# A change to a kernel

A Trainium2 kernel in raw Bass. Each change is traced through the code before it is run; then its result is given, and at the end why.

## The inputs

From the reference program:

~~~python
D_MODEL = 1024
BATCH = 1
SEQ = 512
DEPTH = 2
N_MEM = 256
N_MIXERS = 2
N_GLA = (DEPTH + 1) // 2
N_CONV = DEPTH // 2
GLA_HEADS = 4
GLA_DK = 128
GLA_DV = 256
GLA_QK = GLA_HEADS * GLA_DK
GLA_V = GLA_HEADS * GLA_DV
GLA_GATE_RANK = 16
GLA_GATE_NORM = 16.0
GLA_CHUNK = 64
CONV_CH = D_MODEL
CONV_WIDTH = 31
MEM_HEADS = 4
MEM_DH = 128
MEM_W = MEM_HEADS * MEM_DH
D_FF = 2816
ALPHA = (2 * DEPTH) ** 0.25
BETA = (8 * DEPTH) ** -0.25
LN_EPS = 1e-5
RMS_EPS = 1e-6
GLA_IN = 2 * GLA_QK + 2 * GLA_V + GLA_GATE_RANK + MEM_W
GLA_OUT_IN = GLA_V + MEM_W
CONV_IN = 2 * CONV_CH + MEM_W
CONV_OUT_IN = CONV_CH + MEM_W
kernel_name = "hybrid_gla_conformer_deepnorm_memory"
_drawn_inputs = setup_inputs
def setup_inputs(seed: int = 0) -> dict:
    key = jax.random.key(seed)
    ks = jax.random.split(key, 20)
    nrm = lambda k, shape, s: jax.random.normal(k, shape, jnp.float32) * s
    return {
        "x": nrm(ks[0], (BATCH, SEQ, D_MODEL), 1.0),
        "mem": nrm(ks[1], (BATCH, N_MEM, D_MODEL), 1.0),
        "ln_g": 1.0 + nrm(ks[2], (DEPTH, 3, D_MODEL), 0.01),
        "ln_b": nrm(ks[3], (DEPTH, 3, D_MODEL), 0.01),
        "ffn1_w_gu": nrm(ks[4], (DEPTH, D_MODEL, 2 * D_FF), D_MODEL ** -0.5),
        "ffn1_w_down": nrm(ks[5], (DEPTH, D_FF, D_MODEL), BETA * D_FF ** -0.5),
        "ffn2_w_gu": nrm(ks[6], (DEPTH, D_MODEL, 2 * D_FF), D_MODEL ** -0.5),
        "ffn2_w_down": nrm(ks[7], (DEPTH, D_FF, D_MODEL), BETA * D_FF ** -0.5),
        "mem_w_kv": nrm(ks[8], (DEPTH, D_MODEL, 2 * MEM_W), D_MODEL ** -0.5),
        "gla_w_in": nrm(ks[9], (N_GLA, D_MODEL, GLA_IN), D_MODEL ** -0.5),
        "gla_w_gate2": nrm(ks[10], (N_GLA, GLA_GATE_RANK, GLA_QK), GLA_GATE_RANK ** -0.5),
        "gla_b_gate": nrm(ks[11], (N_GLA, GLA_QK), 0.01),
        "gla_g_onorm": 1.0 + nrm(ks[12], (N_GLA, GLA_DV), 0.01),
        "gla_w_out": nrm(ks[13], (N_GLA, GLA_OUT_IN, D_MODEL), BETA * GLA_OUT_IN ** -0.5),
        "conv_w_in": nrm(ks[14], (N_CONV, D_MODEL, CONV_IN), D_MODEL ** -0.5),
        "conv_w_dw": nrm(ks[15], (N_CONV, CONV_WIDTH, CONV_CH), CONV_WIDTH ** -0.5),
        "conv_b_dw": nrm(ks[16], (N_CONV, CONV_CH), 0.01),
        "conv_ln_g": 1.0 + nrm(ks[17], (N_CONV, CONV_CH), 0.01),
        "conv_ln_b": nrm(ks[18], (N_CONV, CONV_CH), 0.01),
        "conv_w_out": nrm(ks[19], (N_CONV, CONV_OUT_IN, D_MODEL), BETA * CONV_OUT_IN ** -0.5),
    }
def setup_inputs(seed=0):
    import zlib
    import numpy as np
    out = dict(_drawn_inputs(seed))
    spreads = {}
    factors = {'gla_w_gate2': 3.108,
     'gla_b_gate': 24.252,
     'gla_g_onorm': 55.629,
     'conv_b_dw': 8.0,
     'conv_ln_g': 53.668,
     'conv_ln_b': 54.165,
     'mem': 3.328,
     'mem_w_kv': 3.24}
    for name, (base, spread) in spreads.items():
        noise = np.random.default_rng([zlib.crc32(name.encode()), seed]).standard_normal(out[name].shape)
        drawn = base * np.exp(spread * noise) if base else spread * noise
        out[name] = __import__('jax').numpy.asarray(drawn.astype(out[name].dtype))
    for name, factor in factors.items():
        out[name] = (out[name] * factor).astype(out[name].dtype)
    return out
~~~

## The kernel

This version passes the check below. Parts that the changes do not touch are left out, as marked.

~~~python
from contextlib import ExitStack
import concourse.bass as bass
from concourse import mybir
ALU = mybir.AluOpType
ACT = mybir.ActivationFunctionType
F32 = mybir.dt.float32
F32R = mybir.dt.float32r
I32 = mybir.dt.int32
AX_X = mybir.AxisListType.X
P = 128
SEQ = 512
D = 1024
DK = D // P
TB = SEQ // P
# ... lines 15 to 18 left out
HEADS = 4
# ... lines 20 to 23 left out
WIDTH = 31
PAD = WIDTH - 1
# ... lines 26 to 29 left out
GATE_NORM = 16.0
# ... lines 31 to 34 left out
ROW_G, ROW_B = 0, DEPTH * 3 * DK
ROW_BDW = 2 * ROW_B
# ... lines 37 to 39 left out
ROWS = ROW_ONORM + 2
KV_N = 0
N_FFN = FK + 16
FFN_N = [8, 70, 108, 168]
GLA_N, GLA_OUT_N = 46, 62
CONV_N, CONV_OUT_N = 146, 160
DIAG_N = CONV_N + 10
# ... lines 47 to 55 stand in the diff
LN_ROW = {0: 0, 1: 1, 2: 2, 3: 3, 5: 4, 6: 5}
HALVED = [6, 4, 6, 6, DK, 4, 6]
UNIT = [0, 2, 4, 6, 8, 9, 11]
# ... lines 59 to 61 left out
Y_BASE = before(HALVED)
ACC_BASE = before([d - 1 for d in HALVED])
# ... lines 64 to 66 left out
OUT_BANKS = [(0, 1), (2, 3), ((0, 1, 2, 3), (0, 1, 2, 3))]
# ... lines 68 to 73 left out
def x_base(ln, h=1):
    return DK * (UNIT[ln] + h + 1)
# ... lines 76 to 79 left out
RES_BASE = [0, 8, 24, 32, 40, 40, 56]
RES_PER = {0: 1, 1: 2, 2: 1, 3: 1, 5: 2, 6: 1}
# ... lines 82 to 88 stand in the diff
        def views(*specs):
            got = []
            with ExitStack() as part:
                for n, (name, shape, dt) in enumerate(specs):
                    got.append(part.enter_context(nc.sbuf_tensor(name, shape, dt)))
            return got
# ... lines 95 to 99 left out
        prm = sb("prm", [P, ROWS])
        w_dw = sb("w_dw", [P, DK * WIDTH])
        ident = sb("ident", [P, P])
        ones = sb("ones", [P, P])
# ... lines 104 to 106 left out
        xhi = sb("xhi", [P, DK, SEQ], F32R)
        xlo = sb("xlo", [P, DK, SEQ], F32R)
        u = sb("u", [P, DK, SEQ])
        raw = sb("raw", [P, 2, 8, 256])
        whi = sb("whi", [P, 2, 8, 256], F32R)
        wlo = sb("wlo", [P, 2, 8, 256], F32R)
        diag_tmp, = views(("diag_tmp", [P, 8, 2 * P], F32R))
        early_raw, early_hi, early_lo = views(
            ("early_raw", [P, 4, 256], F32), ("early_hi", [P, 4, 256], F32R), ("early_lo", [P, 4, 256], F32R))
        scratch = sb("scratch", [P, 9, SEQ])
# ... lines 117 to 122 stand in the diff
        row_max, neg_max, row_sum, inv_sum = (small[:, 4 * i:4 * i + 4] for i in range(4))
        xin, mem_in, mem_hi, mem_lo, kv_t, kv_v, rows_in, dw_in = views(
# ... lines 125 to 133 left out
        _, states, att0 = views(
            ("q_k", [P, 8, SEQ], F32), ("states", [P, 2, 7, 256], F32), ("att0", [P, TB, P], F32))
        a_spare_g, r_late, _, y_lo, y_hi = views(
            ("a_spare_g", [P, 2, 8, 256], F32R), ("r_late", [P, 8, SEQ], F32), ("mo_qm", [P, 12, SEQ], F32),
            ("y_lo", [P, 8, SEQ], F32R), ("y_hi", [P, 8, SEQ], F32R))
        conv_in, _, qm_c, mo_hi_c, mo_lo_c, kv_c, pp_c, c_lo, cin_hi, cin_lo = views(
            ("conv_in", [P, DK, PAD + SEQ], F32), ("align_c", [P, SEQ - DK * PAD % SEQ], F32), ("qm_c", [P, HEADS, SEQ], F32),
            ("mo_hi_c", [P, HEADS, SEQ], F32R), ("mo_lo_c", [P, HEADS, SEQ], F32R),
            ("kv_c", [P, 2048], F32), ("pp_c", [P, 2048], F32), ("c_lo", [P, DK, SEQ], F32R),
            ("cin_hi", [P, 2, PAD + SEQ], F32R), ("cin_lo", [P, 2, PAD + SEQ], F32R))
# ... lines 144 to 149 stand in the diff
            return qm_g[:, k, :] if k < 4 else r_late[:, k, :]
        R_BANK = [(2, 3), (2, 3), (2, 3), (0, 1)]
# ... lines 152 to 158 left out
        pp_of = [uflat[:, 2048:4096], pp_c[:, :]]
        qm_of = [qm_g, qm_c]
        mo_hi_of, mo_lo_of = [mo_hi_g, mo_hi_c], [mo_lo_g, mo_lo_c]
        bank = [ctx.enter_context(nc.psum_tensor(f"bank{i}", [P, SEQ], F32)) for i in range(8)]
# ... lines 163 to 165 left out
        def mean_at(ln):
            return bank[6][:, :] if HALVED[ln] == DK else bank[5][:, HALF:SEQ]
# ... lines 168 to 170 left out
        raw_loaded = [sem("raw_loaded0"), sem("raw_loaded1")]
        hi_ready, lo_ready, w_used = sem("hi_ready"), sem("lo_ready"), sem("w_used")
# ... lines 173 to 178 left out
        y_even, y_evac, res_done, u0_ready, u_acc, q_acc, sq_done = (
            sem(n) for n in ("y_even", "y_evac", "res_done", "u0_ready", "u_acc", "q_acc", "sq_done"))
        shift_mm, shift_ready, stats_mm, stat_step, var_ready, rs_ready, rstd_diag, mean_mm, rstd_mm = (
# ... lines 182 to 184 left out
        centred, normed, affine_done, x_hi_ready, x_ready = (
            sem(n) for n in ("centred", "normed", "affine_done", "x_hi_ready", "x_ready"))
        gla_evac, z_mm, gate_act, gate_in, gate_chain, exps, prods = (
            sem(n) for n in ("gla_evac", "z_mm", "gate_act", "gate_in", "gate_chain",
                             "exps", "prods"))
        scores_mm, max_done, neg_max_done, p_exp, inv_done, p_norm, pt_mm, pt_evac, mo_mm, mo_hi_done, mo_done = (
            sem(n) for n in ("scores_mm", "max_done", "neg_max_done", "p_exp", "inv_done", "p_norm",
                             "pt_mm", "pt_evac", "mo_mm", "mo_hi_done", "mo_done"))
# ... lines 193 to 199 stand in the diff
        diag_built, diag_stored = sem("diag_built"), sem("diag_stored")
        diag_loaded = [sem("diag_loaded0"), sem("diag_loaded1")]
        early_loaded, early_hi_done, early_done, early_stored = (
            sem(n) for n in ("early_loaded", "early_hi_done", "early_done", "early_stored"))
        conv_lo_loaded = [sem("conv_lo_loaded0"), sem("conv_lo_loaded1")]
        conv_evac, glu_done, taps_done, conv_pad, tap_split, cin_hi_done, cin_done = (
            sem(n) for n in ("conv_evac", "glu_done", "taps_done", "conv_pad", "tap_split",
                             "cin_hi_done", "cin_done"))
# ... lines 208 to 210 left out
        def _(sp):
            def load(n, s, src, free=None):
                if not isinstance(n, int) or n >= 2:
                    if free is None:
                        sp.wait_ge(lo_ready, n - 1)
                    else:
                        sp.wait_ge(hi_ready, free)
                sp.dma_start(raw[:, s, 0:src.shape[1], 0:src.shape[2]], src).then_inc(raw_loaded[s], 16)
            def cols(w, c0, width=256):
                return w[:, :, bass.ds(c0, width)]
            def ffn(f):
# ... lines 222 to 225 left out
                if f == 0:
                    for i in range(FK // 2):
                        load(n0 + 2 * i, 0, cols(w_gu, i * 256))
                        load(n0 + 2 * i + 1, 1, cols(w_gu, i * 256 + FF))
                        if i < 2 * len(TAPS_K):
                            sp.wait_ge(diag_built, i + 1)
                            sp.dma_start(diag_dram[i // 2, i % 2], diag_tmp[:, :, :].bitcast(F32)).then_inc(diag_stored, 16)
                else:
                    def gate_and_up(i):
                        load(n0 + 2 * i, 0, cols(w_gu, i * 256))
                        load(n0 + 2 * i + 1, 1, cols(w_gu, i * 256 + FF))
# ... lines 237 to 243 stand in the diff
                        gate_and_up(0)
                        gate_and_up(1)
                        gate_and_up(2)
                        sp.wait_ge(x_ready, x_base((LN_GLA_OUT, LN_FFN[1])[f - 1]) + DK)
# ... lines 248 to 318 left out
            ffn(1)
# ... lines 320 to 337 stand in the diff
            out_proj(a["conv_w_out"][0], CONV_OUT_N, free=DIAG_N)
            ffn(3)
            to = out[0].rearrange("(b p) d -> p b d", p=P)
            for k in range(DK):
                sp.wait_ge(fin_act, k + 1)
# ... lines 343 to 351 left out
        def _(pool):
            def split_lo(n, s, kc=8, width=256, after_dve=False):
                pool.wait_ge(hi_ready, n + 1)
                if after_dve:
                    pool.wait_ge(lo_ready, n)
                nc.gpsimd.tensor_tensor(wlo[:, s, 0:kc, 0:width], raw[:, s, 0:kc, 0:width],
                                        whi[:, s, 0:kc, 0:width].bitcast(F32), ALU.subtract).then_inc(lo_ready, 1)
# ... lines 359 to 365 left out
            def lo_of(base, ks, tok, lo, hi):
                for k in ks:
                    pool.wait_ge(x_hi_ready, base + k + 1)
                    if base:
                        pool.wait_ge(affine_done, base - DK + k + 1)
                    nc.gpsimd.tensor_tensor(lo[:, k, tok], u[:, k, tok], hi[:, k, tok].bitcast(F32),
                                            ALU.subtract).then_inc(x_ready, 1)
# ... lines 373 to 429 left out
            norm(LN_FFN[1])
# ... lines 431 to 437 stand in the diff
            rsqrt(LN_FFN[3], 0)
            rsqrt(LN_FFN[3], 1)
        @block.scalar
        def _(act):
            def split_hi(turn, s, kc=8, width=256, late=False, used=None):
                n = 2 * turn + s
                if isinstance(n, int) and n >= N_CHUNKS:
# ... lines 445 to 453 stand in the diff
                t0 = FFN_N[f] // 2
                act.wait_ge(w_used, FFN_N[f] + 2 * i + 1)
# ... lines 456 to 470 left out
            def squares(ln, p):
                for t in range(2):
                    d = 2 * p + t
                    if d == 0:
                        act.wait_ge(u0_ready, ln + 1)
                    else:
                        act.wait_ge(y_evac, Y_BASE[ln] + d + 1)
                    if d >= 2:
                        act.wait_ge(q_acc, ACC_BASE[ln] + max(1, d - 2))
                    nc.scalar.activation(sq[t], u[:, d, :], ACT.Square).then_inc(sq_done, 1)
            def half_squares(ln, h, ds):
                tok = tokens(ln, h)
                for d in ds:
# ... lines 484 to 488 left out
                    nc.scalar.activation(sq[d % 2][:, tok], u[:, d, tok], ACT.Square).then_inc(sq_half, 1)
            def shift_copy(ln, b=4):
                act.wait_ge(shift_mm, ln + 1)
                nc.scalar.activation(shift, bank[b][:, :], ACT.Copy, scale=1.0 / P).then_inc(shift_ready, 1)
# ... lines 493 to 499 stand in the diff
                if p == 3:
# ... lines 501 to 510 left out
            def out_proj(ln, n0):
                t0 = n0 // 2
# ... lines 513 to 519 stand in the diff
                squares(ln, 0)
                split_hi(t0 + 3, 1, B_K, used=n0 + 4)
# ... lines 522 to 565 left out
            def exps_of(m, h):
                g = HEADS * m + h
                probs = pp_of[m][:, 0:1024].rearrange("p (b m) -> p b m", b=TB)
# ... lines 569 to 571 left out
                for b in range(TB):
# ... lines 573 to 578 stand in the diff
                act.wait_ge(pt_mm, 2 * g + 1)
                if g:
                    act.wait_ge(mo_mm, g)
                nc.scalar.copy(probs_t[:, 0, :], bank[6][:, :]).then_inc(pt_evac, 1)
# ... lines 583 to 712 left out
            for k in range(8):
# ... lines 714 to 719 left out
                nc.scalar.copy(y_hi[:, k, :], u[:, k, :]).then_inc(y_hi_done, 1)
# ... lines 721 to 723 left out
            t0 = CONV_N // 2
# ... lines 725 to 787 stand in the diff
            ln = LN_FFN[3]
# ... lines 789 to 803 left out
        def _(dve):
            def split_lo(n, s, kc=8, width=256):
                dve.wait_ge(hi_ready, n + 1)
                if not isinstance(n, int) or n:
                    dve.wait_ge(lo_ready, n)
                nc.vector.tensor_tensor(wlo[:, s, 0:kc, 0:width], raw[:, s, 0:kc, 0:width],
                                        whi[:, s, 0:kc, 0:width].bitcast(F32), ALU.subtract).then_inc(lo_ready, 1)
# ... lines 811 to 829 left out
            def add_sum(ln, d):
                dve.wait_ge(y_evac, Y_BASE[ln] + d + 1)
                if isinstance(d, int) and d == 1:
                    dve.wait_ge(u0_ready, ln + 1)
                    nc.vector.tensor_tensor(usum, u[:, 0, :], u[:, 1, :], ALU.add).then_inc(u_acc, 1)
                else:
                    dve.wait_ge(u_acc, ACC_BASE[ln] + d - 1)
                    nc.vector.tensor_tensor(usum, usum, blk(u, d), ALU.add).then_inc(u_acc, 1)
# ... lines 838 to 848 left out
            def scaled_x(ln, d):
                res = RES_BASE[ln] + RES_PER[ln] * d
                src = u if RES_PER[ln] == 1 else xlo[:, :, :].bitcast(F32)
                if d == 0:
                    nc.vector.tensor_scalar(u[:, 0, :], src[:, 0, :], ALPHA, None, ALU.mult).then_inc(res_done, 1)
                else:
                    nc.vector.scalar_tensor_tensor(out=u[:, d, :], in0=src[:, d, :], scalar=ALPHA, in1=shift,
                                                   op0=ALU.mult, op1=ALU.subtract).then_inc(res_done, 1)
                if RES_PER[ln] == 2:
# ... lines 858 to 871 stand in the diff
                    else:
                        dve.wait_ge(w_used, n_used)
                    nc.vector.scalar_tensor_tensor(out=u[:, d, :], in0=bank[banks[t]][:, :], scalar=coef, in1=u[:, d, :],
                                                   op0=ALU.mult, op1=ALU.add).then_inc(y_evac, 1)
# ... lines 876 to 925 left out
            def residual_ffn(f, ln, n0):
# ... lines 927 to 930 left out
                for p in range(4):
# ... lines 932 to 936 left out
                    if p < 3:
                        split_lo(n0 + 4 * p + 4, 0, DOWN_K[0])
# ... lines 939 to 945 stand in the diff
                    for d in (4, 6):
# ... lines 947 to 1000 left out
            def maxima(m, h):
                g = HEADS * m + h
                for j in range(2):
                    dve.wait_ge(scores_mm, 2 * g + j + 1)
                    nc.vector.tensor_reduce(row_max[:, 2 * j:2 * j + 2],
                                            bank[4 + j][:, :].rearrange("p (b m) -> p b m", b=2),
# ... lines 1007 to 1017 stand in the diff
                                            ALU.mult).then_inc(p_norm, 1)
# ... lines 1019 to 1025 left out
            def mo_lo_part(m, h):
                dve.wait_ge(mo_hi_done, HEADS * m + h + 1)
                nc.vector.tensor_tensor(mo_lo_of[m][:, h, :], bank[7][:, :], mo_hi_of[m][:, h, :].bitcast(F32),
                                        ALU.subtract).then_inc(mo_done, 1)
# ... lines 1030 to 1132 left out
            for h in range(HEADS):
# ... lines 1134 to 1142 left out
                for k in (2 * h, 2 * h + 1):
                    dve.wait_ge(y_hi_done, k + 1)
                    nc.vector.tensor_tensor(y_lo[:, k, :], u[:, k, :], y_hi[:, k, :].bitcast(F32),
                                            ALU.subtract).then_inc(y_done, 1)
                if h == 2:
                    split_lo(GLA_OUT_N + 2, 0)
            residual_out(LN_GLA_OUT, GLA_OUT_N)
            dve.sem_inc(early_done, 1)
# ... lines 1151 to 1161 stand in the diff
                    nc.vector.tensor_tensor(cin_lo[:, t, :], conv_in[:, PE_C + t, :], cin_hi[:, t, :].bitcast(F32),
# ... lines 1163 to 1183 stand in the diff
                    d = 2 * i + t
                    if d == 0:
                        take_shift(LN_CONV)
                        continue
# ... lines 1188 to 1195 stand in the diff
                add_square(LN_CONV, 2 * i + 1, 1)
# ... lines 1197 to 1225 stand in the diff
            for k in range(4):
                dve.wait_ge(fin_mm, DK + k + 1)
                nc.vector.tensor_copy(out_tok[:, k, 2:4, :],
# ... lines 1229 to 1239 stand in the diff
                nc.tensor.matmul(to[:, tok], w_hi[:, k, w], lo[:, k_in, tok], start=False, stop=False, skip_group_check=True)
                return nc.tensor.matmul(to[:, tok], w_lo[:, k, w], hi[:, k_in, tok], start=False, stop=stop,
                                        skip_group_check=True)
# ... lines 1243 to 1385 left out
                    part(h, 3)
# ... lines 1387 to 1395 stand in the diff
                    ffn_pair(f, i)
                down_pair(f, 0)
                shift_sum(LN_FFN[f])
# ... lines 1399 to 1421 stand in the diff
                for h in range(2):
                    for p in range(2):
                        pe.wait_ge(lo_ready, n0 + 7 + p)
# ... lines 1425 to 1428 left out
                        for t in range(2):
                            to = bank[OUT_BANKS[2][h][2 * p + t]]
# ... lines 1431 to 1467 left out
            def outputs(m, h):
                g = HEADS * m + h
                v = kv_of[m][:, 1024:2048].rearrange("p (b e) -> p b e", b=MB)
                probs_t = pp_of[m][:, 1024:2048].rearrange("p (b s) -> p b s", b=MB)
                pe.wait_ge(pt_evac, 2 * g + 2)
                for j in range(MB):
                    last = nc.tensor.matmul(bank[7][:, :], v[:, j, h * P:(h + 1) * P], probs_t[:, j, :],
                                            start=(j == 0), stop=(j == MB - 1))
                last.then_inc(mo_mm, 1)
# ... lines 1477 to 1678 left out
            out_halves(LN_GLA_OUT, GLA_OUT_N, mo_hi_g, mo_lo_g, y_hi, y_lo)
# ... lines 1680 to 1686 stand in the diff
                    pe.wait_ge(conv_evac, 20)
                for j in range(TAPS_K[g]):
                    tap = 8 * g + j
# ... lines 1690 to 1710 stand in the diff
            outputs(1, 0)
            scores(1, 1)
            conv_chunk(8, 14)
            transposes(1, 1)
# ... lines 1715 to 1721 stand in the diff
            diag_chunk(1)
            outputs(1, 2)
# ... lines 1724 to 1739 stand in the diff
                    shift_sum(LN_CONV_OUT)
# ... lines 1741 to 1778 left out
~~~

## The check

Each version is built for the chip and then run in the instruction-level simulator with its race detector on. The run must end, and the outputs must be finite and agree with the reference within bounds. A version can fail by a data race, a semaphore race, a deadlock, NaN or inf, wrong values, a read of memory that it has not written, or a refusal by the build. The simulator fills memory that was never written with NaN and refuses most reads of bytes that still belong to an earlier tile.

## Change 1, to the kernel above

~~~diff
--- before.py
+++ after.py
@@ -47,9 +47,13 @@
 N_CHUNKS = 206
 DOWN_K = [4, 4, 7, 7]
 A_K, B_K = 4, 8
-PE_C = 4
+PE_C = 6
 EARLY = 9
-CONV_COLS = [0, D, 256, D + 256, 2 * D, 2 * D + 256, 512, 512 + D, 768, 768 + D]
+CONV_BLOCK = [0, 1, 2, 3, None, None, 6, 7, 4, 5]
+TAP_BLOCK = [0, 2, 4]
+GLU_BLOCK = [0, 1, 2, 3, 6, 7, 4, 5]
+GLU_EVAC = [2, 4, 6, 8, 14, 16, 18, 20]
+LATE = 3
 TAPS_K = [8, 8, 8, 7]
 LN_FFN = [0, 2, 3, 6]
 LN_GLA_OUT, LN_CONV, LN_CONV_OUT = 1, 4, 5
@@ -82,7 +86,7 @@
 def build(nc, a, out):
     kv_dram = nc.dram_tensor("kv_scratch", (DEPTH, P, 2048), F32, kind="Internal").ap()
     diag_dram = nc.dram_tensor("diag_scratch", (len(TAPS_K), 2, P, 8, 2 * P), F32, kind="Internal").ap()
-    lo_dram = nc.dram_tensor("lo_scratch", (EARLY, 2, P, 4, 256), F32, kind="Internal").ap()
+    lo_dram = nc.dram_tensor("lo_scratch", (EARLY, P, 8, 256), F32, kind="Internal").ap()
     with ExitStack() as ctx:
         def sem(name):
             return ctx.enter_context(nc.semaphore(name))
@@ -117,6 +121,7 @@
         usum, qsum, shift, delta, rstd = (scratch[:, i, :] for i in range(5))
         sq = [scratch[:, 5, :], scratch[:, 6, :]]
         act_out = [scratch[:, 7, :], scratch[:, 8, :]]
+        sq_late = sq + act_out
         diag_rstd = rstd
         mean_sq, sq_mean, var, rs = tiny[:, 0:8], tiny[:, 8:12], tiny[:, 12:16], tiny[:, 16:20]
         rms_v, rms_r, minus_half = tiny[:, 20:36], tiny[:, 36:52], tiny[:, 52:68]
@@ -144,6 +149,9 @@
         _, _, a_spare_c = views(("conv_in2", [P, DK * PAD + SEQ - DK * PAD % SEQ + DK * SEQ], F32), ("mo_qm2", [P, 12 * SEQ], F32),
                                 ("a_spare_c", [P, 2, 8, 256], F32R))
         c_hi, = views(("c_hi", [P, DK, SEQ], F32R))
+        _, _, b_hi_c, _, b_lo_c = views(("conv_in3", [P, DK, PAD + SEQ], F32), ("align_c3", [P, SEQ - DK * PAD % SEQ], F32),
+                                        ("b_hi_c", [P, 8, 256], F32R), ("mo_c3", [P, 2 * HEADS, SEQ], F32R),
+                                        ("b_lo_c", [P, 8, 256], F32R))
         out_tok = raw[:, :, :, :].rearrange("p s k n -> p (s k n)").rearrange("p (k b e) -> p k b e", k=DK, b=TB)
         Z_BANK = [6, 7, 5, 4]
         def r_act(k):
@@ -193,7 +201,7 @@
         kdt_mm, kdt_evac, att_mm, att_evac, ds_mm, state_done, o_mm, o_read, ss_done = (
             sem(n) for n in ("kdt_mm", "kdt_evac", "att_mm", "att_evac", "ds_mm", "state_done",
                              "o_mm", "o_read", "ss_done"))
-        reset_done, att_clear = sem("reset_done"), sem("att_clear")
+        reset_done, att_clear, tap_init = sem("reset_done"), sem("att_clear"), sem("tap_init")
         rms_mm, rms_var, rms_rs, rms_diag, rms_bcast, y_scaled, y_ready, y_hi_done, y_done, gla_masks = (
             sem(n) for n in ("rms_mm", "rms_var", "rms_rs", "rms_diag", "rms_bcast", "y_scaled",
                              "y_ready", "y_hi_done", "y_done", "gla_masks"))
@@ -237,7 +245,7 @@
                     def early_load(e):
                         sp.dma_start(early_raw[:, :, :], cols(w_conv[:, 4 * (f - 1):4 * f, :], e * 256 + 256)).then_inc(early_loaded, 16)
                     def early_store(e):
-                        to = lo_dram[bass.ds(e, 1), f - 1].rearrange("e p k n -> p (e k) n")
+                        to = lo_dram[bass.ds(e, 1), :, 4 * (f - 1):4 * f, :].rearrange("e p k n -> p (e k) n")
                         sp.dma_start(to, early_lo[:, :, :].bitcast(F32)).then_inc(early_stored, 16)
                     w_conv = a["conv_w_in"][0].rearrange("(k p) n -> p k n", p=P)
                     if f < 3:
@@ -320,18 +328,32 @@
             ffn(2)
             w = a["conv_w_in"][0].rearrange("(k p) n -> p k n", p=P)
             n = CONV_N
+            def conv_load(j, free=None):
+                if CONV_BLOCK[j] is None:
+                    load(n + j, j % 2, cols(w, 2 * D + 256 * (j - 4)), free)
+                    return
+                if free is None:
+                    sp.wait_ge(lo_ready, n + j - 1)
+                else:
+                    sp.wait_ge(hi_ready, free)
+                c = CONV_BLOCK[j]
+                for g in range(2):
+                    sp.dma_start(raw[:, j % 2, :, g * P:(g + 1) * P],
+                                 cols(w, g * D + c * P, P)).then_inc(raw_loaded[j % 2], 16)
             for j in range(4):
-                load(n + j, j % 2, cols(w, CONV_COLS[j]))
+                conv_load(j)
             sp.wait_ge(x_ready, x_base(LN_FFN[2]) + DK)
             sp.dma_start(kv_of[1], kv_dram[1]).then_inc(kv_loaded, 16)
             sp.wait_ge(early_stored, 16 * (2 * EARLY + 1))
-            load(n + 4, 0, cols(w, CONV_COLS[4]))
+            conv_load(4)
             for j in range(3, 10):
                 sp.wait_ge(w_used, n + j - 1)
-                sp.dma_start(wlo[:, j % 2, :, :].rearrange("p (e k) n -> p e k n", e=2).bitcast(F32),
-                             lo_dram[CONV_COLS[j] // 256 - 1].rearrange("e p k n -> p e k n")).then_inc(conv_lo_loaded[j % 2], 16)
+                for g in range(2):
+                    col = 2 * D + 256 * (j - 4) + P * g if CONV_BLOCK[j] is None else g * D + CONV_BLOCK[j] * P
+                    sp.dma_start(wlo[:, j % 2, :, g * P:(g + 1) * P].bitcast(F32),
+                                 lo_dram[col // 256 - 1, :, :, col % 256:col % 256 + P]).then_inc(conv_lo_loaded[j % 2], 16)
                 if j < 8:
-                    load(n + j + 2, j % 2, cols(w, CONV_COLS[j + 2]), free=n + j + 1)
+                    conv_load(j + 2, free=n + j + 1)
             sp.wait_ge(diag_stored, 16 * 2 * len(TAPS_K))
             diagonals(0)
             diagonals(1)
@@ -431,7 +453,10 @@
             norm(LN_FFN[2])
             nc.gpsimd.memset(conv_in[:, :, 0:PAD], 0.0).then_inc(conv_pad, 1)
             rsqrt(LN_CONV, 0)
-            lo_of(x_base(LN_CONV, 0), range(DK), slice(0, SEQ), c_lo, c_hi)
+            pool.wait_ge(hi_ready, CONV_OUT_N + 4)
+            pool.wait_ge(lo_ready, CONV_OUT_N + 3)
+            pool.wait_ge(rstd_diag, UNIT[LN_CONV] + 1)
+            nc.gpsimd.tensor_tensor(b_lo_c[:, :, :], raw[:, 1, :, :], b_hi_c[:, :, :].bitcast(F32), ALU.subtract).then_inc(lo_ready, 1)
             spare_lo_parts(LN_CONV_OUT, CONV_OUT_N)
             split_lo(CONV_OUT_N + 7, 1, B_K, after_dve=True)
             norm(LN_CONV_OUT)
@@ -445,9 +470,11 @@
                     return
                 if not isinstance(n, int) or n >= 2:
                     act.wait_ge(w_used, n - 1 if used is None else used)
-                loads = turn + 1 if not isinstance(turn, int) or n < DIAG_N else turn - 1
+                loads = turn + 1 if not isinstance(turn, int) or n < DIAG_N else turn + 3
                 if late:
-                    loads = turn - 1
+                    loads = turn + 3
+                elif isinstance(n, int) and CONV_N <= n < DIAG_N:
+                    loads += sum(c is not None for c in CONV_BLOCK[s:n - CONV_N + 1:2])
                 act.wait_ge(raw_loaded[s], 16 * loads)
                 nc.scalar.copy(whi[:, s, 0:kc, 0:width], raw[:, s, 0:kc, 0:width]).then_inc(hi_ready, 1)
             def ffn_pair(f, i, nxt):
@@ -493,7 +520,7 @@
             def spare_split_hi(f):
                 n = FFN_N[f] + FK + 14
                 act.wait_ge(w_used, FFN_N[f] + FK)
-                act.wait_ge(raw_loaded[0], 16 * (n // 2 + 1 if f < 3 else n // 2 - 1))
+                act.wait_ge(raw_loaded[0], 16 * (n // 2 + 1 if f < 3 else n // 2 + 3))
                 nc.scalar.copy(spare_hi[:, 0:DOWN_K[2], :], raw[:, 0, 0:DOWN_K[2], :]).then_inc(hi_ready, 1)
             def down_pair(f, p):
                 t0 = (FFN_N[f] + FK) // 2 + 2 * p
@@ -513,7 +540,7 @@
                 if ln == LN_GLA_OUT:
                     split_hi(t0 + 1, 1, B_K)
                 for i in range(2):
-                    act.wait_ge(raw_loaded[i], 16 * (t0 + 3 if n0 < DIAG_N else t0 + 1))
+                    act.wait_ge(raw_loaded[i], 16 * (t0 + 3 if n0 < DIAG_N else t0 + 5))
                     nc.scalar.copy(a_spare(ln)[:, 0, A_K * i:A_K * i + A_K, :], raw[:, i, 0:A_K, :]).then_inc(hi_ready, 1)
                 shift_copy(ln)
                 split_hi(t0 + 3, 0, B_K, used=n0 + 3)
@@ -573,6 +600,12 @@
                     nc.scalar.activation(probs[:, b, :], bank[4 + b // 2][:, (b % 2) * 256:(b % 2) * 256 + 256],
                                          ACT.Exp, scale=MEM_SCALE, bias=neg_max[:, b:b + 1],
                                          accum_out=row_sum[:, b:b + 1]).then_inc(p_exp, 1)
+            def normalise(m, h):
+                g = HEADS * m + h
+                probs = pp_of[m][:, 0:1024].rearrange("p (b m) -> p b m", b=TB)
+                act.wait_ge(inv_done, g + 1)
+                for b in range(TB):
+                    nc.scalar.activation(probs[:, b, :], probs[:, b, :], ACT.Copy, scale=inv_sum[:, b:b + 1]).then_inc(p_norm, 1)
             def probs_back(m, h):
                 g = HEADS * m + h
                 probs_t = pp_of[m][:, 1024:2048].rearrange("p (b s) -> p b s", b=MB)
@@ -725,63 +758,67 @@
             def conv_step(j, kc=8):
                 act.wait_ge(w_used, CONV_N + j + 1)
                 split_hi(t0 + (j + 2) // 2, j % 2, kc)
-            def a_copies(i):
-                for t in range(2):
-                    nc.scalar.copy(conv_in[:, 2 * i + t, PAD:PAD + SEQ], bank[t][:, :]).then_inc(conv_evac, 1)
-            def sigmoids(i):
-                if i:
-                    act.wait_ge(glu_done, 2 * i)
-                for t in range(2):
-                    nc.scalar.activation(act_out[t], bank[2 + t][:, :], ACT.Sigmoid).then_inc(conv_evac, 1)
+            def gated(j):
+                n, b = GLU_EVAC.index(2 * (j + 1)), 2 * (j % 2)
+                act.wait_ge(w_used, CONV_N + j + 1)
+                nc.scalar.copy(conv_in[:, GLU_BLOCK[n], PAD:PAD + SEQ], bank[b][:, :]).then_inc(conv_evac, 1)
+                if n >= 2:
+                    act.wait_ge(glu_done, n - 1)
+                nc.scalar.activation(act_out[n % 2], bank[b + 1][:, :], ACT.Sigmoid).then_inc(conv_evac, 1)
             for i in range(2):
                 conv_step(2 * i)
-                a_copies(i)
-                act.wait_ge(w_used, CONV_N + 2 * i + 2)
-                sigmoids(i)
+                gated(2 * i)
+                gated(2 * i + 1)
                 conv_step(2 * i + 1)
             for c in range(2):
                 conv_step(4 + c)
                 for t in range(2):
                     nc.scalar.copy(qm_c[:, 2 * c + t, :], bank[2 * c + t][:, :]).then_inc(conv_evac, 1)
             exps_of(1, 0)
+            shift_copy(LN_CONV, 6)
+            normalise(1, 0)
+            act.wait_ge(shift_ready, LN_CONV + 1)
+            act.wait_ge(x_ready, x_base(LN_FFN[2]) + DK)
+            for c in (4, 5):
+                nc.scalar.activation(u[:, c, :], shift, ACT.Identity, scale=-1.0,
+                                     bias=prm[:, ROW_BDW + c:ROW_BDW + c + 1]).then_inc(tap_init, 1)
             conv_step(6)
-            a_copies(2)
+            gated(6)
             probs_back(1, 0)
-            act.wait_ge(w_used, CONV_N + 8)
-            sigmoids(2)
+            gated(7)
             conv_step(7)
             mo_hi_copy(1, 0)
             exps_of(1, 1)
             for t in range(2):
                 act.wait_ge(glu_done, 4 + t + 1)
                 nc.scalar.copy(cin_hi[:, t, :], conv_in[:, PE_C + t, :]).then_inc(cin_hi_done, 1)
+            normalise(1, 1)
             act.sem_inc(hi_ready, len(TAPS_K))
-            act.wait_ge(w_used, DIAG_N - 1)
-            a_copies(3)
+            gated(8)
             probs_back(1, 1)
-            act.wait_ge(w_used, DIAG_N)
-            sigmoids(3)
-            shift_copy(LN_CONV, 0)
+            gated(9)
             mo_hi_copy(1, 1)
+            squares(LN_CONV, 0)
             exps_of(1, 2)
-            squares(LN_CONV, 0)
+            normalise(1, 2)
+            squares(LN_CONV, 1)
             probs_back(1, 2)
-            squares(LN_CONV, 1)
             mo_hi_copy(1, 2)
             exps_of(1, 3)
             split_hi(CONV_OUT_N // 2, 0, A_K)
+            normalise(1, 3)
             probs_back(1, 3)
-            act.wait_ge(w_used, DIAG_N + len(TAPS_K))
-            for t in range(2):
-                c = PE_C + t
-                nc.scalar.activation(u[:, c, :], bank[2 + t][:, :], ACT.Identity,
-                                     bias=prm[:, ROW_BDW + c:ROW_BDW + c + 1]).then_inc(conv_evac, 1)
             mo_hi_copy(1, 3)
             split_hi(CONV_OUT_N // 2, 1, A_K)
-            squares(LN_CONV, 2)
-            squares(LN_CONV, 3)
+            for d in range(4, DK):
+                act.wait_ge(y_evac, Y_BASE[LN_CONV] + d + 1)
+                if d < 6:
+                    act.wait_ge(q_acc, ACC_BASE[LN_CONV] + 3)
+                nc.scalar.activation(sq_late[d - 4], u[:, d, :], ACT.Square).then_inc(sq_done, 1)
             split_hi(CONV_OUT_N // 2 + 1, 0, B_K)
-            split_hi(CONV_OUT_N // 2 + 1, 1, B_K)
+            act.wait_ge(raw_loaded[1], 16 * (CONV_OUT_N // 2 + 4))
+            act.wait_ge(mo_mm, 2 * HEADS)
+            nc.scalar.copy(b_hi_c[:, :, :], raw[:, 1, :, :]).then_inc(hi_ready, 1)
             affine(LN_CONV, 0, range(DK), c_hi, ROW_CG, ROW_CB, ACT.Silu)
             out_proj(LN_CONV_OUT, CONV_OUT_N)
             ffn(3)
@@ -858,14 +895,15 @@
                     dve.wait_ge(res_done, res + 1)
                     nc.vector.scalar_tensor_tensor(out=u[:, d, :], in0=xhi[:, d, :].bitcast(F32), scalar=ALPHA,
                                                    in1=u[:, d, :], op0=ALU.mult, op1=ALU.add).then_inc(res_done, 1)
-            def residual_pair(ln, p, n_used, coef, banks, between=None):
+            def residual_pair(ln, p, n_used, coef, banks, between=None, scaled=None):
                 for t in range(2):
                     d = 2 * p + t
                     if t == 1 and between is not None:
                         split_lo(*between)
                     if t == 1 and p:
                         add_square(ln, d - 1, 0)
-                    scaled_x(ln, d)
+                    if d != scaled:
+                        scaled_x(ln, d)
                     dve.wait_ge(res_done, RES_BASE[ln] + RES_PER[ln] * (d + 1))
                     if t == 0:
                         dve.wait_ge(y_even, EVEN_BASE[ln] + p + 1)
@@ -939,7 +977,7 @@
                         residual_pair(ln, p, n0 + 4 * p + 4, 0.5, DOWN_BANKS[p], (n0 + 4 * p + 5, 1, DOWN_K[1]))
                 norm_by_halves(ln, n0 + 16, 0.5, DOWN_BANKS[3], n0 + 16 if f < 3 else None)
             def residual_out(ln, n0):
-                residual_pair(ln, 0, n0 + 3, 1.0, OUT_BANKS[0])
+                residual_pair(ln, 0, n0 + 3, 1.0, OUT_BANKS[0], scaled=0 if ln == LN_CONV_OUT else None)
                 split_lo(n0 + 6, 0)
                 residual_pair(ln, 1, n0 + 4, 1.0, OUT_BANKS[1])
                 for h in range(2):
@@ -1007,11 +1045,16 @@
                                             AX_X, ALU.max).then_inc(max_done, 1)
                 dve.wait_ge(max_done, 2 * g + 2)
                 nc.vector.tensor_scalar(neg_max, row_max, -MEM_SCALE, None, ALU.mult).then_inc(neg_max_done, 1)
+            def inverse(m, h):
+                g = HEADS * m + h
+                dve.wait_ge(p_exp, 4 * g + 4)
+                if m:
+                    dve.wait_ge(p_norm, 4 * g)
+                nc.vector.reciprocal(inv_sum, row_sum).then_inc(inv_done, 1)
             def normalise(m, h):
                 g = HEADS * m + h
                 probs = pp_of[m][:, 0:1024].rearrange("p (b m) -> p b m", b=TB)
-                dve.wait_ge(p_exp, 4 * g + 4)
-                nc.vector.reciprocal(inv_sum, row_sum).then_inc(inv_done, 1)
+                inverse(m, h)
                 dve.wait_ge(inv_done, g + 1)
                 for b in range(TB):
                     nc.vector.tensor_scalar(probs[:, b, :], probs[:, b, :], inv_sum[:, b:b + 1], None,
@@ -1151,11 +1194,10 @@
             dve.sem_inc(early_stored, 16)
             ffn(1)
             ffn(2)
-            def glu(i, c_evac):
-                dve.wait_ge(conv_evac, c_evac)
-                for t in range(2):
-                    nc.vector.tensor_tensor(conv_in[:, 2 * i + t, PAD:PAD + SEQ], conv_in[:, 2 * i + t, PAD:PAD + SEQ],
-                                            act_out[t], ALU.mult).then_inc(glu_done, 1)
+            def glu(n):
+                dve.wait_ge(conv_evac, GLU_EVAC[n])
+                row = conv_in[:, GLU_BLOCK[n], PAD:PAD + SEQ]
+                nc.vector.tensor_tensor(row, row, act_out[n % 2], ALU.mult).then_inc(glu_done, 1)
             def cin_lo_parts():
                 for t in range(2):
                     dve.wait_ge(cin_hi_done, t + 1)
@@ -1163,21 +1205,30 @@
                                             ALU.subtract).then_inc(cin_done, 1)
             def after_diagonals():
                 dve.sem_inc(lo_ready, 7 + len(TAPS_K))
-            def taps(i, between):
-                dve.wait_ge(glu_done, (2, 4, 8)[i])
-                for j in range(WIDTH):
-                    for t in range(2):
-                        c = (0, 2, 6)[i] + t
+            def taps(i, between, lag=0):
+                at = {}
+                for pos in range(WIDTH + lag):
+                    for t, j in ((0, pos), (1, pos - lag)):
+                        if not 0 <= j < WIDTH:
+                            continue
+                        c = TAP_BLOCK[i] + t
                         src = conv_in[:, c, j:j + SEQ]
                         w = w_dw[:, c * WIDTH + j:c * WIDTH + j + 1]
                         if j == 0:
+                            dve.wait_ge(glu_done, GLU_BLOCK.index(c) + 1)
+                        if j == 0 and i < 2:
                             nc.vector.tensor_scalar(u[:, c, :], src, w, prm[:, ROW_BDW + c:ROW_BDW + c + 1],
                                                     ALU.mult, ALU.add).then_inc(taps_done, 1)
                         else:
-                            dve.wait_ge(taps_done, 2 * WIDTH * i + 2 * (j - 1) + t + 1)
+                            if j == 0:
+                                dve.wait_ge(tap_init, t + 1)
+                            else:
+                                dve.wait_ge(taps_done, 2 * WIDTH * i + at[t])
                             nc.vector.scalar_tensor_tensor(out=u[:, c, :], in0=src, scalar=w, in1=u[:, c, :],
                                                            op0=ALU.mult, op1=ALU.add).then_inc(taps_done, 1)
-                    for step, *which in between.get(j, ()):
+                        at[t] = sum(at.get(("n", x), 0) for x in (0, 1)) + 1
+                        at["n", t] = at.get(("n", t), 0) + 1
+                    for step, *which in between.get(pos, ()):
                         step(*which)
             def take_out_shift(i):
                 for t in range(2):
@@ -1188,8 +1239,13 @@
                     nc.vector.tensor_tensor(u[:, d, :], u[:, d, :], shift, ALU.subtract).then_inc(y_evac, 1)
                     add_sum(LN_CONV, d)
             def pe_blocks():
-                dve.wait_ge(conv_evac, 22)
-                take_out_shift(2)
+                dve.wait_ge(w_used, DIAG_N + len(TAPS_K))
+                for t in range(2):
+                    d = PE_C + t
+                    nc.vector.scalar_tensor_tensor(out=u[:, d, :], in0=bank[2 + t][:, :],
+                                                   scalar=prm[:, ROW_BDW + d:ROW_BDW + d + 1], in1=shift,
+                                                   op0=ALU.add, op1=ALU.subtract).then_inc(y_evac, 1)
+                    add_sum(LN_CONV, d)
             def add_squares(i):
                 if i:
                     add_square(LN_CONV, 2 * i, 0)
@@ -1197,29 +1253,40 @@
             dve.wait_ge(x_ready, x_base(LN_FFN[2]) + DK)
             dve.wait_ge(conv_pad, 1)
             split_lo(CONV_N + 2, 0)
-            glu(0, 4)
-            taps(0, {15: [(glu, 1, 8)], 30: [(maxima, 1, 0)]})
+            glu(0)
+            taps(0, {LATE - 1: [(glu, 1)], 15: [(glu, 2)], 18: [(glu, 3)]}, LATE)
             dve.wait_ge(taps_done, 2 * WIDTH)
             dve.sem_inc(y_evac, 1)
-            taps(1, {2: [(normalise, 1, 0)], 17: [(maxima, 1, 1), (glu, 2, 16), (mo_lo_part, 1, 0)],
-                     20: [(cin_lo_parts,), (after_diagonals,), (normalise, 1, 1)]})
+            taps(1, {2: [(maxima, 1, 0)], 5: [(inverse, 1, 0)],
+                     20: [(glu, 4), (glu, 5), (maxima, 1, 1), (mo_lo_part, 1, 0)], 23: [(inverse, 1, 1)],
+                     24: [(cin_lo_parts,), (after_diagonals,)]})
             dve.wait_ge(taps_done, 4 * WIDTH)
-            glu(3, 20)
-            mo_lo_part(1, 1)
-            maxima(1, 2)
             take_out_shift(0)
-            normalise(1, 2)
             take_out_shift(1)
-            taps(2, {6: [(add_squares, 0)], 13: [(mo_lo_part, 1, 2), (maxima, 1, 3)], 15: [(normalise, 1, 3)],
-                     18: [(add_squares, 1)], 25: [(split_lo, CONV_OUT_N, 0, A_K)], 28: [(mo_lo_part, 1, 3)],
-                     29: [(pe_blocks,)], 30: [(split_lo, CONV_OUT_N + 1, 1, A_K)]})
+            glu(6)
+            glu(7)
+            taps(2, {0: [(mo_lo_part, 1, 1)], 1: [(maxima, 1, 2)], 4: [(add_squares, 0), (inverse, 1, 2)], 9: [(add_squares, 1)],
+                     18: [(mo_lo_part, 1, 2), (maxima, 1, 3)], 21: [(inverse, 1, 3)], 27: [(split_lo, CONV_OUT_N, 0, A_K)],
+                     29: [(mo_lo_part, 1, 3)]})
             dve.wait_ge(taps_done, 6 * WIDTH)
-            take_out_shift(3)
-            add_squares(2)
-            add_squares(3)
+            dve.sem_inc(y_evac, 2)
+            add_sum(LN_CONV, 4)
+            add_sum(LN_CONV, 5)
+            pe_blocks()
+            dve.sem_inc(q_acc, 4)
+            split_lo(CONV_OUT_N + 1, 1, A_K)
             split_lo(CONV_OUT_N + 2, 0)
             norm(LN_CONV, 0)
-            split_lo(CONV_OUT_N + 3, 1)
+            def c_low(ks):
+                for k in ks:
+                    dve.wait_ge(x_hi_ready, x_base(LN_CONV, 0) + k + 1)
+                    dve.wait_ge(affine_done, x_base(LN_CONV, 0) - DK + k + 1)
+                    nc.vector.tensor_tensor(c_lo[:, k, :], u[:, k, :], c_hi[:, k, :].bitcast(F32),
+                                            ALU.subtract).then_inc(x_ready, 1)
+            c_low(range(0, 4))
+            dve.wait_ge(x_ready, x_base(LN_CONV, 0) + 1)
+            scaled_x(LN_CONV_OUT, 0)
+            c_low(range(4, DK))
             dve.wait_ge(x_ready, x_base(LN_CONV, 0) + DK)
             residual_out(LN_CONV_OUT, CONV_OUT_N)
             ffn(3)
@@ -1229,11 +1296,13 @@
                                       bank[FIN_BANK[k]][:, HALF:SEQ].rearrange("p (b e) -> p b e", b=2)).then_inc(fin_dve, 1)
         @block.tensor
         def _(pe):
+            def mm3_of(to, w_hi, w_lo, k, t, hi, lo, start, stop):
+                w = slice(t * P, t * P + P)
+                nc.tensor.matmul(to, w_hi[:, k, w], hi, start=start, stop=False)
+                nc.tensor.matmul(to, w_hi[:, k, w], lo, start=False, stop=False)
+                return nc.tensor.matmul(to, w_lo[:, k, w], hi, start=False, stop=stop)
             def mm3(to, s, k, t, hi, lo, start, stop):
-                w = slice(t * P, t * P + P)
-                nc.tensor.matmul(to, whi[:, s, k, w], hi, start=start, stop=False)
-                nc.tensor.matmul(to, whi[:, s, k, w], lo, start=False, stop=False)
-                return nc.tensor.matmul(to, wlo[:, s, k, w], hi, start=False, stop=stop)
+                return mm3_of(to, whi[:, s], wlo[:, s], k, t, hi, lo, start, stop)
             def mm3_half(h, to, w_hi, w_lo, k, t, hi, lo, k_in, start, stop):
                 w, tok = slice(t * P, t * P + P), slice(HALF * h, HALF * h + HALF)
                 nc.tensor.matmul(to[:, tok], w_hi[:, k, w], hi[:, k_in, tok], start=start, stop=False, skip_group_check=True)
@@ -1387,9 +1456,6 @@
             def shift_sum(ln, b=4):
                 pe.wait_ge(y_evac, Y_BASE[ln] + 1)
                 nc.tensor.matmul(bank[b][:, :], ones[:, :], u[:, 0, :], start=True, stop=True).then_inc(shift_mm, 1)
-            def keep_busy(count, w, x):
-                for _ in range(count):
-                    nc.tensor.matmul(bank[4][:, :], w, x, start=True, stop=True)
             def ffn(f, between=None):
                 ffn_pair(f, 0, between)
                 with pe.Fori(1, FK // 2) as i:
@@ -1399,23 +1465,25 @@
                 for p in range(1, 3):
                     down_pair(f, p)
                 down_halves(f)
-            def out_a(ln, n0, p, m, mo_hi, mo_lo):
+            def out_a(ln, n0, p, m, mo_hi, mo_lo, ts=(0, 1)):
                 pe.wait_ge(lo_ready, n0 + p + 1)
                 pe.wait_ge(mo_done, HEADS * (m + 1))
-                for t in range(2):
+                for t in ts:
                     for k in range(A_K):
                         last = mm3(bank[OUT_BANKS[p][t]][:, :], p, k, t, mo_hi[:, k, :], mo_lo[:, k, :], k == 0, False)
-                last.then_inc(w_used, 1)
+                if ts[-1] == 1:
+                    last.then_inc(w_used, 1)
             def out_b(ln, n0, p, y_h, y_l, base):
                 pe.wait_ge(lo_ready, n0 + 2 + p + 1)
                 if p == 0 and base is not None:
                     by_halves(0, (0, 1), y_h, y_l, base, False).then_inc(w_used, 1)
                     return
+                w_hi, w_lo = (whi[:, p], wlo[:, p]) if base is None else (b_hi_c, b_lo_c)
                 for t in range(2):
                     for k in range(B_K):
                         if p == 0 and t == 0:
                             pe.wait_ge(y_done, k + 1)
-                        last = mm3(bank[OUT_BANKS[p][t]][:, :], p, k, t, y_h[:, k, :], y_l[:, k, :], False, k == B_K - 1)
+                        last = mm3_of(bank[OUT_BANKS[p][t]][:, :], w_hi, w_lo, k, t, y_h[:, k, :], y_l[:, k, :], False, k == B_K - 1)
                     last.then_inc(w_used if t else y_even, 1)
             def out_halves(ln, n0, mo_hi, mo_lo, y_h, y_l):
                 spare = a_spare(ln)
@@ -1680,7 +1748,7 @@
             ffn(1)
             ffn(2)
             n0 = CONV_N
-            def diag_chunk(g):
+            def diag_chunk(g, between=None):
                 pe.wait_ge(diag_loaded[g % 2], 32 * (g // 2 + 1))
                 if g == 0:
                     pe.wait_ge(cin_done, 2)
@@ -1690,21 +1758,25 @@
                     for t in range(2):
                         last = mm3(bank[2 + t][:, :], g % 2, j, t, cin_hi[:, t, tap:tap + SEQ], cin_lo[:, t, tap:tap + SEQ],
                                    tap == 0, tap == WIDTH - 1)
+                    if j == 2 and between is not None:
+                        between(1, 3)
                 last.then_inc(w_used, 1)
             def conv_chunk(j, read=None):
                 if read is not None:
                     pe.wait_ge(conv_evac, read)
                 if j > 2:
                     pe.wait_ge(hi_ready, n0 + j + 1)
-                    pe.wait_ge(conv_lo_loaded[j % 2], 16 * ((j - 1) // 2))
+                    pe.wait_ge(conv_lo_loaded[j % 2], 32 * ((j - 1) // 2))
                 chunk(n0 + j, j % 2, (2 * (j % 2), 2 * (j % 2) + 1), split=(j == 2))
             first_chunks(LN_FFN[2], n0, (0, 1), (2, 3))
             for j in range(2, 6):
                 conv_chunk(j, 2 * (j - 1))
             pe.wait_ge(conv_evac, 9)
             scores(1, 0)
+            shift_sum(LN_CONV, 6)
             pe.wait_ge(conv_evac, 10)
             conv_chunk(6)
+            pe.wait_ge(shift_ready, LN_CONV + 1)
             transposes(1, 0)
             pe.wait_ge(conv_evac, 12)
             conv_chunk(7)
@@ -1715,7 +1787,6 @@
             conv_chunk(9, 16)
             outputs(1, 1)
             pe.wait_ge(conv_evac, 18)
-            shift_sum(LN_CONV, 0)
             scores(1, 2)
             diag_chunk(0)
             transposes(1, 2)
@@ -1724,16 +1795,24 @@
             scores(1, 3)
             diag_chunk(2)
             transposes(1, 3)
-            diag_chunk(3)
-            outputs(1, 3)
-            pe.wait_ge(shift_ready, LN_CONV + 1)
+            diag_chunk(3, outputs)
             out_a(LN_CONV_OUT, CONV_OUT_N, 0, 1, mo_hi_c, mo_lo_c)
-            pe.wait_ge(conv_evac, 22)
-            out_a(LN_CONV_OUT, CONV_OUT_N, 1, 1, mo_hi_c, mo_lo_c)
-            sums(LN_CONV, 0)
-            keep_busy(4, xhi[:, 0, 0:P], xhi[:, 0, :])
+            pe.wait_ge(u_acc, ACC_BASE[LN_CONV] + DK - 1)
+            nc.tensor.matmul(mean_at(LN_CONV), ones[:, :], usum, start=True, stop=True).then_inc(mean_mm, 1)
+            parts = [(0, usum, None), (4, qsum, None)] + [(4, sq_late[d - 4], d) for d in range(4, DK)]
+            for c0, x, d in parts:
+                if d is None:
+                    pe.wait_ge(q_acc, ACC_BASE[LN_CONV] + 3)
+                else:
+                    pe.wait_ge(sq_done, Y_BASE[LN_CONV] + d + 1)
+                for b in range(TB):
+                    last = nc.tensor.matmul(bank[5][:, c0 + b:c0 + b + 1], x[:, b * P:(b + 1) * P], ones[:, 0:1],
+                                            start=(c0 == 0 and b == 0), stop=(d == DK - 1 and b == TB - 1),
+                                            skip_group_check=True)
+            last.then_inc(stats_mm, 1)
+            out_a(LN_CONV_OUT, CONV_OUT_N, 1, 1, mo_hi_c, mo_lo_c, (0,))
             spread_rstd(LN_CONV, 0)
-            keep_busy(4, xhi[:, 0, 0:P], xhi[:, 0, :])
+            out_a(LN_CONV_OUT, CONV_OUT_N, 1, 1, mo_hi_c, mo_lo_c, (1,))
             for p in range(2):
                 out_b(LN_CONV_OUT, CONV_OUT_N, p, c_hi, c_lo, x_base(LN_CONV, 0))
                 if p == 0:
~~~

### Trace

1. The diff, hunk by hunk:
   - Constants: `PE_C` 4 to 6, new `CONV_BLOCK`, `TAP_BLOCK`, `GLU_BLOCK`, `GLU_EVAC`.
   - `lo_dram` reshaped to (EARLY, P, 8, 256), with `early_store` to match.
   - `sq_late` is `sq + act_out`.
   - New views `b_hi_c` and `b_lo_c`; new semaphore `tap_init`.
   - SP: conv loads as two halves on `raw_loaded`, two low loads on `conv_lo_loaded`.
   - Pool: the LN_CONV `lo_of` goes, one subtraction into `b_lo_c` comes, incrementing `lo_ready`.
   - Act: load counts, `normalise`, `gated`, early `shift_copy` from bank 6, `tap_init` writes to `u` rows 4 and 5, late squares, copy into `b_hi_c`.
   - DVE: `scaled`, `inverse`, lagged `taps`, rewritten `pe_blocks`, new `c_low`.
   - PE: `mm3_of`, split `out_a`, `out_b` reading `b_hi_c`/`b_lo_c`, `outputs` inside `diag_chunk(3)`, statistics in bank 5.

2. Low-part DRAM. For j=3, block 3: col 384 gives index 0, col 1408 gives 4. For j=4: 2048 gives 7. For j=6, block 6: 768 gives 2. For j=5: 2304 gives 8, the last of EARLY = 9. Offsets `col % 256` are 0 or 128. Two DMAs of 16 match `32 * ((j - 1) // 2)`.

3. `raw_loaded` counts. Gated chunks on slot 0 are j=0,2,6,8, four extra loads; slot 1 also has four (1,3,7,9). The later constant moves from `turn - 1` to `turn + 3`, the same four. For j=6 the sum over `CONV_BLOCK[0:7:2]` is 3, matching blocks 0, 2 and 6.

4. Gating counts. `gated(0..3)` bring `conv_evac` to 8, the `qm_c` copies to 12, and `gated(6..9)` to 14, 16, 18, 20, as `GLU_EVAC` says. Rows are 0,1,2,3,6,7,4,5. `cin_hi` waits `glu_done` 5 and 6, rows 6 and 7, which are `PE_C + t`. Taps on rows 4 and 5 wait for 7 and 8. `act_out[n % 2]` is rewritten only after `glu_done >= n - 1`. These close.

5. Is the early shift a cycle? PE `shift_sum(LN_CONV, 6)` waits `y_evac`, given after `taps(0)`, which needs only `conv_evac` up to 8. Chunks 0 to 3 precede it on PE. Act `exps_of(1, 0)` waits for `maxima` in `taps(1)` at position 2, after `taps(0)`. `inverse` at position 5 needs those exponentials. No cycle. Bank 6 is protected from `transposes(1, 0)` by `pe.wait_ge(shift_ready, LN_CONV + 1)`.

6. `p_norm` now has two incrementing engines. `inverse(1, 0)` waits for 16, all from DVE, and Act adds only after `inv_done` 5. For h=1 it waits for 20, so Act has finished with `inv_sum`. The two phases are ordered.

7. Taps. `at[t]` holds the total count after the last tap on that row, so the wait covers it even with lag 3. For i=2 each first tap reads `u` after `tap_init >= t + 1`. `y_evac` goes 1, 2, 4, then 6 by `sem_inc`, then 7 and 8 in `pe_blocks`; each `add_sum` waits d + 1. Closed.

8. Statistics. Squares 0 to 3 bring `q_acc` to 3, and rows 4 and 5 wait for that before reusing `sq`. PE waits `u_acc` base + 7 before `out_a` touches bank 2, so the `pe_blocks` reads are over. In bank 5 the first matmul has start; columns 4 to 7 are first written with bits clear and overwrite, then add, as the Trainium skill's PSUM page states for accumulation flags. Closed.

9. `scaled_x(LN_CONV_OUT, 0)` overwrites `u[:, 0, :]` after `x_ready` base + 1, which follows the `c_low` read of row 0. Closed.

10. Where do the new views lie? `views` allocates from one stack point and releases, and no permanent allocation stands between the conv views. In floats per partition:
    - `conv_in` 8·542 = 4336, plus `align_c` 512 − 240 = 272, gives 4608.
    - `qm_c` 4608 to 6656, `mo_hi_c` to 8704, `mo_lo_c` to 10752, `kv_c` 10752 to 12800, `pp_c` to 14848.
    - `b_hi_c` is 4608 to 6656, the bytes of `qm_c`. `mo_c3` skips 4096. `b_lo_c` is 10752 to 12800, the bytes of `kv_c`.
    - `a_spare_c`: `conv_in2` is 240 + 512 − 240 + 4096 = 4608, `mo_qm2` is 6144, so it starts at 10752. Its plane `[:, 0]` is 10752 to 12800.

    So `b_lo_c` and `a_spare_c[:, 0]` are the same bytes.

11. Are old uses finished? Act copies into `b_hi_c` after `mo_mm >= 2 * HEADS`, so scores and outputs are past. Pool writes `b_lo_c` after `hi_ready >= CONV_OUT_N + 4`, which that copy gives. The old `kv_c` reads are closed.

12. Is the new use finished before the spare parts arrive? Act, straight after `affine(LN_CONV, ...)`, runs `out_proj(LN_CONV_OUT, CONV_OUT_N)`. For this layer its body begins with `act.wait_ge(raw_loaded[i], 16 * (... t0 + 5))` and `nc.scalar.copy(a_spare(ln)[:, 0, A_K * i:A_K * i + A_K, :], raw[:, i, 0:A_K, :])`. For i=0 this writes `b_lo_c[:, 0:4]`, for i=1 `b_lo_c[:, 4:8]`. The body of `a_spare` is left out; the only conv view of that name is `a_spare_c`.

13. What could order this with PE? PE reads `b_lo_c` in `out_b` with p=1, after `by_halves` for p=0, and signals `y_even` and `w_used`. Act tests neither before the two copies: its first `used=` waits (`n0 + 3`, `n0 + 4`) come later. The raw loads refill slots whose previous contents are released by `lo_ready` or `hi_ready`; the body of SP `out_proj` is left out, and the printed `load` has no wait on `w_used`. Freeing slot 1 shows at most that Pool wrote `b_lo_c`, not that PE read it. Slot 0 needs only the earlier chunk, so even Pool's write is not shown before Act's first copy.

14. Does timing hide it? Act reaches the copies once its eight affines are done. PE needs the affine output, then all p=0 matmuls, before the p=1 reads. The overwrite therefore tends to come first, and the low parts would become high parts of other weights. The write and the reads are on different engines with no semaphore between them.

15. Weighing: counts, banks and waits of the gate, taps, shift and statistics close. The fault that stands is the overlap of `b_lo_c` with `a_spare_c[:, 0]`, written by Act while PE `out_b(..., 1, ...)` still has to read it. Wrong values would follow, but the unordered accesses are what the race detector should meet first. The reservation is the unprinted `a_spare` and SP `out_proj`. The forecast is a data race in SBUF.

Verdict before the run: it fails with a data race (chance of passing: 14 in 100).

### Result

The version failed with a data race.

~~~text
RaceCondition: Single-core race (core 0)
WRITE(a_spare_c) without proper synchronization with prior op WRITE(b_lo_c) which is Pool instruction #133, but this WRITE is only synchronized with Pool instructions through #132.
Prior Instruction I-937 :  PL TensorTensor wait:S[rstd_diag]>=9 out=[dt.float32r@b_lo_c_set:[[2048, 128], [1, 2048]]] in=[dt.float32@raw_set+2048:[[4096, 128], [1, 2048]], dt.float32@b_hi_c_set:[[2048, 128], [1, 2048]]] op=AluOpType.subtract  update:S[lo_ready]++1
Current Instruction I-2407 : ACT TensorCopy wait:S[raw_loaded0]>=1360 out=[dt.float32r@a_spare_c_set:[[4096, 128], [1, 1024]]] in=[dt.float32@raw_set:[[4096, 128], [1, 1024]]]  update:S[hi_ready]++1
~~~

## Trying a fix

Steps 10 and 13 found it: Act's I-2407 writes `a_spare_c` over `b_lo_c` from I-937, Pool's #133, synchronized only through #132. A repair needs bytes clear of both spare planes; past `c_lo`, the retired `cin_hi`/`cin_lo` offer them, so early spare copies stay.

~~~diff
--- before.py
+++ after.py
@@ -151,5 +151,5 @@
         c_hi, = views(("c_hi", [P, DK, SEQ], F32R))
         _, _, b_hi_c, _, b_lo_c = views(("conv_in3", [P, DK, PAD + SEQ], F32), ("align_c3", [P, SEQ - DK * PAD % SEQ], F32),
-                                        ("b_hi_c", [P, 8, 256], F32R), ("mo_c3", [P, 2 * HEADS, SEQ], F32R),
+                                        ("b_hi_c", [P, 8, 256], F32R), ("mo_c3", [P, 2 * HEADS + 2 * DK, SEQ], F32R),
                                         ("b_lo_c", [P, 8, 256], F32R))
         out_tok = raw[:, :, :, :].rearrange("p s k n -> p (s k n)").rearrange("p (k b e) -> p k b e", k=DK, b=TB)
~~~

The gap becomes 24 rows, 12288 floats, so `b_lo_c` starts at 18944 and ends at 20992, within the old `cin` bytes and clear of `a_spare_c` and `c_lo`. Pool's `rsqrt(LN_CONV, 0)` needs statistics, which PE gathers after the last `diag_chunk`, so the old reads are over. No count changes. The risk is a second fault, likely in the unprinted SP `out_proj` or in slot 1 of `raw`. A pass is more likely than not. Chance of passing: 72 in 100.

The patched version passed the check.

The run confirms that the move clears the reported race in the simulator; nothing was run on a chip. It cures the fault: `b_lo_c` no longer shares bytes with `a_spare_c`. No wait or count changes, so Act's early spare copies keep their overlap and no part of the change is given up. The try says that a repair "needs bytes clear of both spare planes". That is too strong: ordering Act's copies after Pool's write and PE's reads is another kind of repair, which was not tried. The printed waits also show, without the left-out body of `rsqrt`, that the old `cin_hi` and `cin_lo` reads are over. Pool waits for `lo_ready` at `CONV_OUT_N + 3`. DVE gives that count with `split_lo(CONV_OUT_N + 2, 0)`, after `pe_blocks` has waited for `w_used` at `DIAG_N + len(TAPS_K)`, the count that `diag_chunk(3)` gives.

## Why change 1 failed

The rule comes from the message: a second write to the same bytes by another engine must be synchronised with the prior one. It holds for two views of different names that share an address.

Before the change, DVE's `split_lo(CONV_OUT_N + 3, 1)` put these low parts into slot 1 of `wlo`. The printed rewrite of that slot, Pool's `split_lo(CONV_OUT_N + 7, 1, ...)`, follows Act's `split_hi(..., used=n0 + 4)`, which waits for PE's use.

A chip would be exposed too. The Trainium skill's architecture page calls unsynced concurrent access to the same memory by the independent engines a real hazard.

The trace in hindsight. The forecast was right. Step 10 decided it by placing both views at 10752, and step 13 found the reported pair: "even Pool's write is not shown before Act's first copy".

Step 15 ranks another pair first: "written by Act while PE `out_b(..., 1, ...)` still has to read it". The message names Pool's write against Act's write. The patched version separates the bytes and so removes both pairs.

Steps 12 and 13 rested on the left-out `a_spare` and SP `out_proj`. The message settles that the copy targets `a_spare_c`. Step 14's timing is a guess that no run tested.

To carry over. When a change adds a view into an overlaid SBUF region, add up its start and end and compare it with every other view of that region, later phases' buffers included. For each overlap, find the waits that order the earlier uses before the new write, and the new write and its reads before the next writer.
